# A change to a kernel

A Trainium2 kernel in Tile. Each change is traced through the code before it is run; then its result is given, and at the end why.

## The inputs

From the reference program:

~~~python
D_MODEL = 1024
BATCH = 1
SEQ = 1024
DEPTH = 1
CHUNK = 64
N_MIXERS = 2
N_SSM_LAYERS = (DEPTH + N_MIXERS - 1) // N_MIXERS
N_ATTN_LAYERS = DEPTH // N_MIXERS
SSM_EXPAND = 2
SSM_D_INNER = SSM_EXPAND * D_MODEL
SSM_HEAD_DIM = 64
SSM_HEADS = SSM_D_INNER // SSM_HEAD_DIM
SSM_GROUPS = 8
SSM_HPG = SSM_HEADS // SSM_GROUPS
SSM_STATE = 128
SSM_CONV = 4
SSM_CONV_DIM = SSM_D_INNER + 2 * SSM_GROUPS * SSM_STATE
SSM_IN_DIM = SSM_D_INNER + SSM_CONV_DIM + SSM_HEADS
DIFF_HEAD_DIM = 64
DIFF_HEADS = D_MODEL // (2 * DIFF_HEAD_DIM)
DIFF_V_DIM = 2 * DIFF_HEAD_DIM
Q_BLOCK = 128
FF_DIM = 4 * D_MODEL
DEEPNORM_ALPHA = (2 * DEPTH) ** 0.25
DEEPNORM_BETA = (8 * DEPTH) ** -0.25
EPS = 1e-5
kernel_name = "hybrid_ssd_diffattn_deepnorm_adaln"
_first_inputs = setup_inputs
_narrow_inputs = setup_inputs
~~~

The reference program's inputs, by name, type and shape:

~~~text
x: float32 [1, 1024, 1024]
c: float32 [1, 1024]
ada_w: float32 [1, 1024, 6144]
ada_b: float32 [1, 6144]
ln1_g: float32 [1, 1024]
ln1_b: float32 [1, 1024]
ln2_g: float32 [1, 1024]
ln2_b: float32 [1, 1024]
mlp_w1: float32 [1, 1024, 4096]
mlp_w2: float32 [1, 4096, 1024]
ssm_w_in: float32 [1, 1024, 6176]
ssm_conv_w: float32 [1, 4, 4096]
ssm_conv_b: float32 [1, 4096]
ssm_dt_bias: float32 [1, 32]
ssm_a_log: float32 [1, 32]
ssm_d: float32 [1, 32]
ssm_norm_w: float32 [1, 2048]
ssm_w_out: float32 [1, 2048, 1024]
attn_w_qkv: float32 [0, 1024, 3072]
attn_lq1: float32 [0, 64]
attn_lk1: float32 [0, 64]
attn_lq2: float32 [0, 64]
attn_lk2: float32 [0, 64]
attn_subln_w: float32 [0, 128]
attn_w_out: float32 [0, 1024, 1024]
~~~

## The kernel

This version passes the check below.

~~~python
import math
from contextlib import ExitStack
import concourse.bass as bass
import concourse.tile as tile
from concourse import mybir
from concourse.masks import make_identity
from concourse._compat import with_exitstack
F32 = mybir.dt.float32
F32R = mybir.dt.float32r
AF = mybir.ActivationFunctionType
ALU = mybir.AluOpType
PSUM = bass.MemoryType.PSUM
DRAM = bass.MemoryType.DRAM
P = 128
D = 1024
S = 1024
KT = D // P
NG = 8
HPG = 4
NH = 32
HD = 64
DI = 2048
FF = 4096
NF = FF // P
C = 128
NC = S // C
ALPHA = 2.0 ** 0.25
EPS = 1e-5
@with_exitstack
def trunk(ctx: ExitStack, tc: tile.TileContext, a: dict, out: bass.AP):
    nc = tc.nc
    vec, act, pool, pe, sp = nc.vector, nc.scalar, nc.gpsimd, nc.tensor, nc.sync
    dram = ctx.enter_context(tc.tile_pool(name="dram", bufs=1, space=DRAM))
    y_dram = [dram.tile([P, S], F32, name=f"y_dram{k}", tag=f"y_dram{k}") for k in range(DI // P)]
    a_dram = dram.tile([NC * NH, C], F32, name="a_dram")
    con = ctx.enter_context(tc.tile_pool(name="con", bufs=1))
    def const(shape, name, dt=F32):
        return con.tile(shape, dt, name=name, tag=name)
    phA = ExitStack()
    ca = phA.enter_context(tc.tile_pool(name="ca", bufs=1, reuse_waits="tile"))
    def consta(shape, name, dt=F32):
        return ca.tile(shape, dt, name=name, tag=name)
    c_sb = consta([P, KT], "c_sb")
    sp.dma_start(c_sb, a["c"])
    adab = consta([P, 6, KT], "adab")
    sp.dma_start(adab, a["ada_b_cols"])
    ident = const([P, P], "ident")
    make_identity(nc, ident)
    ones = consta([P, P], "ones")
    vec.memset(ones, 1.0)
    ones_r = consta([P, P], "ones_r", F32R)
    vec.tensor_copy(ones_r, ones)
    triu = consta([P, P], "triu")
    pool.affine_select(triu, ones, pattern=[[1, P]], compare_op=ALU.is_ge, fill=0.0, base=0, channel_multiplier=-1)
    trils = consta([P, P], "trils")
    pool.affine_select(trils, ones, pattern=[[-1, P]], compare_op=ALU.is_ge, fill=0.0, base=-1, channel_multiplier=1)
    ii = consta([2 * NH, NH], "ii")
    vec.tensor_copy(ii[0:NH, :], ident[0:NH, 0:NH])
    vec.tensor_copy(ii[NH:2 * NH, :], ident[NH:2 * NH, NH:2 * NH])
    eps_c = const([P, 1], "eps_c")
    vec.memset(eps_c, EPS)
    csil = consta([P, KT], "csil")
    act.activation(csil, c_sb, AF.Silu)
    mod2 = const([P, 2, KT], "mod2")
    g1b = const([P, D], "g1b")
    g2b = const([P, D], "g2b")
    ln1c = const([P, 2, KT], "ln1c")
    h2s = const([P, KT], "h2s")
    h2b = const([P, KT], "h2b")
    psm = ctx.enter_context(tc.tile_pool(name="psm", bufs=2, space=PSUM))
    mod1 = consta([P, KT, 2], "mod1")
    convw = consta([P, 32, 4], "convw")
    convb = consta([P, 32], "convb")
    dcol = consta([P, DI // P], "dcol")
    nwcol = consta([P, DI // P], "nwcol")
    dtb = consta([P, NH], "dtb")
    nega = consta([P, NH], "nega")
    dt = consta([P, NC, NH], "dt")
    acs = consta([P, NC, NH], "acs")
    wend = consta([P, NC, NH], "wend")
    dcb = consta([P, NC, NH], "dcb")
    hp = phA.enter_context(tc.tile_pool(name="hp", bufs=1, reuse_waits="tile"))
    hh = hp.tile([P, KT, S], F32R, name="hh", tag="hh")
    hl = hp.tile([P, KT, S], F32R, name="hl", tag="hl")
    wp = phA.enter_context(tc.tile_pool(name="wp", bufs=2, reuse_waits="tile"))
    queue = {}
    def load_behind(dst, src):
        with tc.issue_after(queue["head"]):
            sp.dma_start(dst, src)
    def split(src, hi, lo, e_hi, e_lo):
        if e_hi is act:
            act.copy(hi, src)
        else:
            e_hi.tensor_copy(hi, src)
        e_lo.tensor_tensor(lo, src, hi.bitcast(F32), op=ALU.subtract)
    def passes(xh, xl, wh, wl):
        return ((wh, xh), (wl, xh), (wh, xl))
    def load_w(t):
        raw = wp.tile([P, KT, P], F32, name="wraw", tag="wraw", bufs=4)
        load_behind(raw, a["w_in"][t])
        hi = wp.tile([P, KT, P], F32R, name="whi", tag="whi")
        lo = wp.tile([P, KT, P], F32R, name="wlo", tag="wlo")
        split(raw, hi, lo, act, pool)
        return hi, lo
    def proj(t):
        hi, lo = load_w(t)
        ps = psm.tile([P, 2, 512], F32, name="mm", tag="mm")
        for hf in range(2):
            ts = slice(hf * 512, hf * 512 + 512)
            for k in range(KT):
                for i, (w_, x_) in enumerate(((hi, hh), (lo, hh), (hi, hl))):
                    pe.matmul(ps[:, hf, :], lhsT=w_[:, k, :], rhs=x_[:, k, ts],
                              start=(k == 0 and i == 0), stop=(k == KT - 1 and i == 2))
        return ps
    def conv(ps, ct, dst, tmp=None):
        src = ps.rearrange("p a b -> p (a b)")
        if tmp is None:
            act.activation(dst, src, AF.Identity, scale=convw[:, ct, 3:4], bias=convb[:, ct:ct + 1])
        else:
            act.copy(tmp, src)
            src = tmp
            vec.tensor_scalar(dst, src, convw[:, ct, 3:4], convb[:, ct:ct + 1], op0=ALU.mult, op1=ALU.add)
        for j in range(1, 4):
            vec.scalar_tensor_tensor(dst[:, j:S], src[:, 0:S - j], convw[:, ct, 3 - j:4 - j], dst[:, j:S],
                                     op0=ALU.mult, op1=ALU.add)
        act.activation(dst, dst, AF.Silu)
    sbA = ExitStack()
    gp = sbA.enter_context(tc.tile_pool(name="gp", bufs=2, side="right", reuse_waits="tile"))
    hd = ExitStack()
    psh = hd.enter_context(tc.tile_pool(name="psh", bufs=1, space=PSUM))
    hdp = hd.enter_context(tc.tile_pool(name="hdp", bufs=2, reuse_waits="tile"))
    hring = gp.tile([P, 2, S], F32, name="hring", tag="zt", bufs=1)
    hps = [psm.tile([P, 2, 512], F32, name="mm", tag="mm") for _ in range(2)]
    hps.append(psh.tile([P, 2, 512], F32, name="mmh", tag="mmh"))
    for j in range(KT):
        ada = hdp.tile([P, KT, 2 * P], F32, name="ada", tag="ada", bufs=3)
        for q in range(4 if j == 0 else 1):
            n = 2 if j == 0 else KT
            sp.dma_start(ada[:, q * n:(q + 1) * n, :], a["ada_a"][j][:, q * n:(q + 1) * n, :])
        xt = hdp.tile([P, S], F32, name="xt", tag="xt", bufs=3)
        sp.dma_start(xt, a["xT"][j])
        wr = hdp.tile([P, 3 * P], F32, name="wr", tag="wr")
        queue["head"] = sp.dma_start(wr, a["w_head"][j]).ins
        if j == 0:
            sp.dma_start(convw, a["conv_w"])
            sp.dma_start(convb, a["conv_b"])
        wh = hdp.tile([P, 3 * P], F32R, name="wh", tag="wh")
        wl = hdp.tile([P, 3 * P], F32R, name="wl", tag="wl")
        split(wr, wh, wl, act, pool)
        acc = hdp.tile([P, 2, 2 * P], F32, name="macc", tag="macc")
        for k in range(KT):
            av_ = acc[:, k % 2, :]
            if k < 2:
                vec.tensor_scalar(av_, ada[:, k, :], csil[:, k:k + 1], None, op0=ALU.mult)
            else:
                vec.scalar_tensor_tensor(av_, ada[:, k, :], csil[:, k:k + 1], av_, op0=ALU.mult, op1=ALU.add)
        pm = psh.tile([P, 2], F32, name="pm", tag="pm", bufs=2)
        for i in range(2):
            for q in range(2):
                pe.matmul(pm[:, i:i + 1], lhsT=acc[:, q, i * P:(i + 1) * P], rhs=ones[:, 0:1],
                          start=(q == 0), stop=(q == 1))
        vec.tensor_scalar(mod1[:, j, 0:1], pm[:, 0:1], adab[:, 1, j:j + 1], 1.0, op0=ALU.add, op1=ALU.add)
        vec.tensor_scalar(mod1[:, j, 1:2], pm[:, 1:2], adab[:, 0, j:j + 1], None, op0=ALU.add)
        hf32 = hring[:, j % 2, :]
        act.activation(hh[:, j, :], xt, AF.Identity, scale=mod1[:, j, 0:1], bias=mod1[:, j, 1:2])
        act.activation(hf32, xt, AF.Identity, scale=mod1[:, j, 0:1], bias=mod1[:, j, 1:2])
        (vec if j % 2 == 0 else pool).tensor_tensor(hl[:, j, :], hf32, hh[:, j, :].bitcast(F32), op=ALU.subtract)
        for n in range(3):
            for hf in range(2):
                ts = slice(hf * 512, hf * 512 + 512)
                for i, (w_, x_) in enumerate(((wh, hh), (wl, hh), (wh, hl))):
                    pe.matmul(hps[n][:, hf, :], lhsT=w_[:, n * P:(n + 1) * P], rhs=x_[:, j, ts],
                              start=(j == 0 and i == 0), stop=(j == KT - 1 and i == 2))
    for dst, name in ((dcol, "d"), ):
        load_behind(dst[0:64, :], a["ssm_d"][0:1, :].partition_broadcast(64).squeeze(1))
        load_behind(dst[64:128, :], a["ssm_d"][1:2, :].partition_broadcast(64).squeeze(1))
    load_behind(nwcol, a["norm_w"])
    sp.dma_start(dtb, a["dt_bias"].partition_broadcast(P).squeeze(1))
    sp.dma_start(nega, a["a_log"].partition_broadcast(P).squeeze(1))
    load_behind(ln1c, a["ln1_cols"])
    wdr = hdp.tile([P, KT, NH], F32, name="wdr", tag="wdr", bufs=1)
    sp.dma_start(wdr, a["w_dt"])
    wd = hdp.tile([P, KT, 2 * NH], F32R, name="wd", tag="wd", bufs=1)
    split(wdr, wd[:, :, 0:NH], wd[:, :, NH:2 * NH], vec, vec)
    def new_group():
        return dict(
            B=gp.tile([P, S], F32, name="Bt", tag="Bt"),
            C=gp.tile([P, S], F32, name="Ct", tag="Ct"),
            x=gp.tile([P, 2, S], F32, name="xs", tag="xs"),
            y=[None, None],
        )
    groups = [new_group()]
    for ps, ct, dst in zip(hps, (16, 24, 0), (groups[0]["B"], groups[0]["C"], groups[0]["x"][:, 0, :])):
        conv(ps, ct, dst, hdp.tile([P, S], F32, name="ctmp", tag="ada", bufs=3))
    dtv = hdp.tile([2 * NH, S], F32, name="dtv", tag="xt", bufs=3)
    for hf in range(2):
        ts = slice(hf * 512, hf * 512 + 512)
        pd = psh.tile([2 * NH, 512], F32, name="pd", tag="pm", bufs=2)
        for k in range(KT):
            for i, x_ in enumerate((hh, hl)):
                pe.matmul(pd, lhsT=wd[:, k, :], rhs=x_[:, k, ts],
                          start=(k == 0 and i == 0), stop=(k == KT - 1 and i == 1))
        act.copy(dtv[:, ts], pd)
    pdt = psh.tile([P, NC, NH], F32, name="pdt", tag="pm", bufs=2)
    for c in range(NC):
        pe.matmul(pdt[:, c, :], lhsT=dtv[:, c * C:(c + 1) * C], rhs=ii, start=True, stop=True)
    scr = hdp.tile([P, 8, NC, NH], F32, name="scr", tag="ada", bufs=3)
    names = []
    def small(name):
        names.append(name)
        return scr[:, len(names) - 1]
    v = small("v")
    vec.tensor_tensor(v, pdt, dtb.unsqueeze(1).broadcast_to([P, NC, NH]), op=ALU.add)
    e = small("e")
    vec.scalar_tensor_tensor(e, v, -1.0, v, op0=ALU.mult, op1=ALU.max)
    act.activation(e, e, AF.Exp, scale=-1.0)
    den = small("den")
    vec.tensor_scalar(den, e, 2.0, None, op0=ALU.add)
    vec.reciprocal(den, den)
    vec.tensor_tensor(e, e, den, op=ALU.mult)
    s2 = small("s2")
    vec.tensor_tensor(s2, e, e, op=ALU.mult)
    pl = small("pl")
    vec.tensor_scalar(pl, s2, 1.0 / 15.0, None, op0=ALU.mult)
    for q in (13, 11, 9, 7, 5, 3):
        vec.scalar_tensor_tensor(pl, pl, 1.0 / q, s2, op0=ALU.add, op1=ALU.mult)
    vec.scalar_tensor_tensor(pl, pl, 1.0, e, op0=ALU.add, op1=ALU.mult)
    vec.tensor_scalar(v, v, 0.0, None, op0=ALU.max)
    vec.scalar_tensor_tensor(dt, pl, 2.0, v, op0=ALU.mult, op1=ALU.add)
    act.activation(nega, nega, AF.Exp)
    av = small("av")
    vec.scalar_tensor_tensor(av, dt, -1.0, nega.unsqueeze(1).broadcast_to([P, NC, NH]), op0=ALU.mult, op1=ALU.mult)
    avf = av.rearrange("p a b -> p (a b)")
    for lhs, dst, fn in ((triu, acs, AF.Copy), (trils, wend, AF.Exp), (ones, dcb, AF.Exp)):
        pa = psh.tile([P, NC * NH], F32, name="pa", tag="pm", bufs=2)
        pe.matmul(pa, lhsT=lhs, rhs=avf, start=True, stop=True)
        if fn == AF.Copy:
            vec.tensor_copy(dst.rearrange("p a b -> p (a b)"), pa)
        else:
            act.activation(dst.rearrange("p a b -> p (a b)"), pa, fn)
    acsf = acs.rearrange("p a b -> p (a b)")
    pat = psh.tile([P, 2, P], F32, name="pat", tag="pm", bufs=2)
    for i in range(2):
        pe.transpose(pat[:, i, :], acsf[:, i * P:(i + 1) * P], identity=ident)
    at = scr[:, 7].rearrange("p a b -> p (a b)").rearrange("p (i l) -> p i l", i=2)
    vec.tensor_copy(at, pat)
    sp.dma_start(a_dram.rearrange("(i p) l -> p i l", p=P), at)
    hd.close()
    ssp = sbA.enter_context(tc.tile_pool(name="ssp", bufs=2, reuse_waits="tile"))
    pss = sbA.enter_context(tc.tile_pool(name="pss", bufs=1, space=PSUM, reuse_waits="tile"))
    def ssd_chunk(g, c):
        G = groups[g]
        ts = slice(c * C, (c + 1) * C)
        hs = slice(g * HPG, (g + 1) * HPG)
        last = c == NC - 1
        if c % 4 == 0:
            G["y"][c // 4] = ssp.tile([P, 2, 512], F32, name="y", tag="y", bufs=3)
        yt = G["y"][c // 4]
        ar = ssp.tile([P, HPG, C], F32, name="ar", tag="ar")
        r0 = c * NH + g * HPG
        sp.dma_start(ar, a_dram[r0:r0 + HPG, :].partition_broadcast(P))
        px = pss.tile([P, 512], F32, name="px", tag="px")
        pe.transpose(px[:, 0:P], G["x"][:, 0, ts], identity=ident)
        pe.transpose(px[:, P:2 * P], G["x"][:, 1, ts], identity=ident)
        if not last:
            pe.transpose(px[:, 2 * P:3 * P], G["B"][:, ts], identity=ident)
        pe.matmul(px[:, 3 * P:4 * P], lhsT=G["B"][:, ts], rhs=G["C"][:, ts], start=True, stop=True)
        X = ssp.tile([P, HPG, HD], F32, name="X", tag="X")
        vec.tensor_tensor(X, px[:, 0:2 * P].rearrange("p (h d) -> p h d", h=HPG),
                          dt[:, c, hs].unsqueeze(2).broadcast_to([P, HPG, HD]), op=ALU.mult)
        cbm = ssp.tile([P, C], F32, name="cbm", tag="cbm")
        vec.tensor_tensor(cbm, px[:, 3 * P:4 * P], triu, op=ALU.mult)
        if not last:
            bt = ssp.tile([P, P], F32, name="bt", tag="bt")
            act.copy(bt, px[:, 2 * P:3 * P])
            xd = ssp.tile([P, HPG, HD], F32, name="xd", tag="xd")
            pool.tensor_tensor(xd, X, wend[:, c, hs].unsqueeze(2).broadcast_to([P, HPG, HD]), op=ALU.mult)
        dec = ssp.tile([P, HPG, C], F32, name="dec", tag="dec")
        for h in range(HPG):
            vec.tensor_scalar(dec[:, h, :], ar[:, h, :], acs[:, c, g * HPG + h:g * HPG + h + 1], 0.0,
                              op0=ALU.subtract, op1=ALU.min)
        act.activation(dec, dec, AF.Exp)
        vec.tensor_tensor(dec, dec, cbm.unsqueeze(1).broadcast_to([P, HPG, C]), op=ALU.mult)
        if c > 0:
            ea = ssp.tile([P, HPG, C], F32, name="ea", tag="ea")
            act.activation(ea, ar, AF.Exp)
            pool.tensor_tensor(ea, ea, G["C"][:, ts].unsqueeze(1).broadcast_to([P, HPG, C]), op=ALU.mult)
        py = pss.tile([P, 2, C], F32, name="py", tag="py")
        H = G.get("H")
        for j in range(2):
            for i in range(2):
                h = 2 * j + i
                pe.matmul(py[i * HD:(i + 1) * HD, j, :], lhsT=X[:, h, :], rhs=dec[:, h, :],
                          start=True, stop=(c == 0))
            if c > 0:
                for i in range(2):
                    h = 2 * j + i
                    pe.matmul(py[i * HD:(i + 1) * HD, j, :], lhsT=H[:, h, :], rhs=ea[:, h, :],
                              start=False, stop=True)
        for j in range(2):
            o = (c % 4) * C
            vec.scalar_tensor_tensor(yt[:, j, o:o + C], G["x"][:, j, ts], dcol[:, 2 * g + j:2 * g + j + 1],
                                     py[:, j, :], op0=ALU.mult, op1=ALU.add)
        if not last:
            pst = pss.tile([P, HPG, HD], F32, name="pst", tag="pst")
            pe.matmul(pst.rearrange("p h d -> p (h d)"), lhsT=bt, rhs=xd.rearrange("p h d -> p (h d)"),
                      start=True, stop=True)
            hn = ssp.tile([P, HPG, HD], F32, name="hn", tag="hn")
            if c == 0:
                vec.tensor_copy(hn, pst)
            else:
                vec.tensor_tensor(hn, H, dcb[:, c, hs].unsqueeze(2).broadcast_to([P, HPG, HD]), op=ALU.mult)
                vec.tensor_tensor(hn, hn, pst, op=ALU.add)
            G["H"] = hn
    def gate(g, T):
        G = groups[g]
        yt = G["y"][T]
        ts = slice(T * 512, T * 512 + 512)
        gt = yt
        pool.tensor_tensor(gt, yt, G["z"][:, :, ts], op=ALU.mult)
        s0 = ssp.tile([P, 512], F32, name="s0", tag="s0")
        s1 = ssp.tile([P, 512], F32, name="s1", tag="s1")
        act.activation(s0, gt[:, 0, :], AF.Square)
        sq = act.activation(s1, gt[:, 1, :], AF.Square)
        with tc.issue_after(sq.ins):
            act.preload_act_table_set("natural_log_exp_and_others")
        vec.tensor_tensor(s0, s0, s1, op=ALU.add)
        sh = ssp.tile([P, 512], F32R, name="sh", tag="sh")
        sl = ssp.tile([P, 512], F32R, name="sl", tag="sl")
        split(s0, sh, sl, vec, vec)
        pr = pss.tile([P, 512], F32, name="pr", tag="pr")
        pe.matmul(pr, lhsT=ones_r, rhs=sh, start=True, stop=False)
        pe.matmul(pr, lhsT=ones_r, rhs=sl, start=False, stop=True)
        m = ssp.tile([P, 512], F32, name="m", tag="s1")
        vec.tensor_scalar(m, pr, 1.0 / 256.0, EPS, op0=ALU.mult, op1=ALU.add)
        r = ssp.tile([P, 512], F32, name="r", tag="sl")
        act.activation(r, m, AF.Ln)
        act.activation(r, r, AF.Exp, scale=-0.5)
        q = ssp.tile([P, 512], F32, name="q", tag="s0")
        act.activation(q, r, AF.Square)
        vec.tensor_tensor(q, m, q, op=ALU.mult)
        vec.scalar_tensor_tensor(r, q, 3.0, r, op0=ALU.subtract, op1=ALU.mult)
        for j in range(2):
            vec.scalar_tensor_tensor(gt[:, j, :], gt[:, j, :], nwcol[:, 2 * g + j:2 * g + j + 1], r,
                                     op0=ALU.mult, op1=ALU.mult)
            sp.dma_start(y_dram[2 * g + j][:, ts], gt[:, j, :])
    def mods_block(b):
        acc = ssp.tile([P, 512], F32, name="mac", tag="mac", bufs=1)
        for kq in range(4):
            ad = ssp.tile([P, 2, 512], F32, name="adr", tag="adr", bufs=1)
            sp.dma_start(ad, a["ada_r"][b, kq])
            for i in range(2):
                k = kq * 2 + i
                if k == 0:
                    vec.tensor_scalar(acc, ad[:, 0, :], csil[:, 0:1], None, op0=ALU.mult)
                else:
                    vec.scalar_tensor_tensor(acc, ad[:, i, :], csil[:, k:k + 1], acc, op0=ALU.mult, op1=ALU.add)
        pm = pss.tile([P, 512], F32, name="pmr", tag="pr")
        if b < 4:
            for i in range(4):
                pe.matmul(pm[:, i:i + 1], lhsT=acc[:, i * P:(i + 1) * P], rhs=ones[:, 0:1], start=True, stop=True)
            w, o = b // 2, (b % 2) * 4
            vec.tensor_tensor(mod2[:, w, o:o + 4], pm[:, 0:4], adab[:, 3 + w, o:o + 4], op=ALU.add)
        else:
            pe.matmul(pm, lhsT=ones, rhs=acc, start=True, stop=True)
            dst = (g1b if b < 6 else g2b)[:, (b % 2) * 512:(b % 2) * 512 + 512]
            vec.tensor_tensor(dst, pm, dst, op=ALU.add)
    load_behind(g1b, a["ada_b_rows"][0:1, :].partition_broadcast(P).squeeze(1))
    load_behind(g2b, a["ada_b_rows"][1:2, :].partition_broadcast(P).squeeze(1))
    vec.tensor_scalar(nwcol, nwcol, -0.5, None, op0=ALU.mult)
    def emit_z(g, j):
        if j == 0:
            groups[g]["z"] = gp.tile([P, 2, S], F32, name="zt", tag="zt", bufs=1)
        ps = proj(2 * g + j)
        act.activation(groups[g]["z"][:, j, :], ps.rearrange("p a b -> p (a b)"), AF.Silu)
    work = []
    def pop(n):
        for _ in range(min(n, len(work))):
            work.pop(0)()
    debt = 0.0
    slots = []
    for g in range(NG):
        slots += [("B", g, 0), ("C", g, 0), ("x", g, 0), ("x", g, 1)]
        if g > 0:
            slots += [("z", g - 1, 0), ("z", g - 1, 1)]
    slots += [("z", NG - 1, 0), ("z", NG - 1, 1)]
    slots = slots[3:]
    for n, (kind, g, j) in enumerate(slots):
        if kind == "B":
            groups.append(new_group())
        if kind == "z":
            emit_z(g, j)
            if j == 1:
                work += [lambda g=g: gate(g, 0), lambda g=g: gate(g, 1)]
        else:
            base = {"B": 32 + g, "C": 40 + g, "x": 16 + 2 * g + j}[kind]
            ps = proj(base)
            conv(ps, base - 16, groups[g]["x"][:, j, :] if kind == "x" else groups[g][kind])
            if kind == "x" and j == 1:
                work += [lambda g=g, c=c: ssd_chunk(g, c) for c in range(NC)]
        if n % 5 == 0 and n // 5 < 8:
            mods_block(n // 5)
        debt += 2.0 if g == NG - 1 else 10.0 / 6.0
        pop(int(debt))
        debt -= int(debt)
    pop(len(work))
    sbA_close = sbA.close
    sbA_close()
    phA.close()
    ps2 = ctx.enter_context(tc.tile_pool(name="ps2", bufs=2, space=PSUM, reuse_waits="tile"))
    per = ctx.enter_context(tc.tile_pool(name="per", bufs=1, side="right", reuse_waits="tile"))
    h2h = per.tile([P, KT, S], F32R, name="h2h", tag="h2h")
    h2l = per.tile([P, KT, S], F32R, name="h2l", tag="h2l")
    res = per.tile([P, NC, D], F32, name="res", tag="res")
    def rstd_of(pl_, var, n, nm):
        m = pl_.tile([P, n], F32, name="rm" + nm, tag="rm" + nm)
        vec.tensor_scalar(m, var, EPS, None, op0=ALU.add)
        r = pl_.tile([P, n], F32, name="rr" + nm, tag="rr" + nm)
        act.activation(r, m, AF.Ln)
        act.activation(r, r, AF.Exp, scale=-0.5)
        q = pl_.tile([P, n], F32, name="rq" + nm, tag="rq" + nm)
        vec.tensor_tensor(q, r, r, op=ALU.mult)
        vec.tensor_tensor(q, q, m, op=ALU.mult)
        vec.tensor_scalar(q, q, -0.5, 1.5, op0=ALU.mult, op1=ALU.add)
        vec.tensor_tensor(r, r, q, op=ALU.mult)
        return r
    def stats(pl_, src, mv, nm):
        st = pl_.tile([P, 2, 6], F32, name="st" + nm, tag="st" + nm)
        for i in range(2):
            vec.bn_stats(st[:, i, :], src[:, i * 512:(i + 1) * 512])
        vec.bn_aggr(mv, st.rearrange("p a b -> p (a b)"))
    lnp = ctx.enter_context(tc.tile_pool(name="lnp", bufs=1, reuse_waits="tile"))
    lg = lnp.tile([P, D], F32, name="lg", tag="lg")
    lbb = lnp.tile([P, D], F32, name="lbb", tag="lbb")
    ob = ExitStack()
    ob_pool = ob.enter_context(tc.tile_pool(name="ob", bufs=2, side="right", reuse_waits="tile"))
    yp0 = ExitStack()
    yp0_pool = yp0.enter_context(tc.tile_pool(name="yp0", bufs=1, reuse_waits="tile"))
    vec.scalar_tensor_tensor(h2s, mod2[:, 1, :], 1.0, ln1c[:, 0, :], op0=ALU.add, op1=ALU.mult)
    vec.scalar_tensor_tensor(h2b, mod2[:, 1, :], 1.0, ln1c[:, 1, :], op0=ALU.add, op1=ALU.mult)
    vec.tensor_tensor(h2b, h2b, mod2[:, 0, :], op=ALU.add)
    def ln1(T, sts):
        mv = lnp.tile([P, 4, 2], F32, name="mv", tag="mv")
        for t in range(4):
            vec.bn_aggr(mv[:, t, :], sts[t].rearrange("p a b -> p (a b)"))
        r = rstd_of(lnp, mv[:, :, 1], 4, "1")
        for t in range(4):
            row = res[:, T * 4 + t, :]
            vec.tensor_scalar(row, row, mv[:, t, 0:1], r[:, t:t + 1], op0=ALU.subtract, op1=ALU.mult)
        ts = slice(T * 512, T * 512 + 512)
        for k in range(KT):
            if k % 2 == 0:
                pt = ps2.tile([P, 2, 512], F32, name="mm2", tag="mm2")
            for t in range(4):
                pe.transpose(pt[:, k % 2, t * P:(t + 1) * P], res[:, T * 4 + t, k * P:(k + 1) * P], identity=ident)
            h2 = lnp.tile([P, 512], F32, name="h2", tag="h2", bufs=2)
            act.activation(h2, pt[:, k % 2, :], AF.Identity, scale=h2s[:, k:k + 1], bias=h2b[:, k:k + 1])
            split(h2, h2h[:, k, ts], h2l[:, k, ts], vec, vec if k % 2 == 0 else pool)
    def residual(T):
        for t in range(4):
            row = res[:, T * 4 + t, :]
            vec.tensor_tensor(row, row, lg, op=ALU.mult)
            vec.tensor_tensor(row, row, lbb, op=ALU.add)
    KL = 2
    def y_tiles(T, k, yp):
        if T == 1 and k < KT:
            return h2h[:, k, 512:1024], h2l[:, k, 512:1024]
        return [yp.tile([P, 512], F32R, name=f"y{i}_{k}", tag=f"y{i}_{k}") for i in range(2)]
    def out_pass(T, Dh, yt, yp, sts):
        ds_ = slice(Dh * 512, Dh * 512 + 512)
        po = [psm.tile([P, 2, 512], F32, name="mm", tag="mm") if Dh == 0 else
              ps2.tile([P, 2, 512], F32, name="mm2", tag="mm2") for _ in range(2)]
        ws = []
        for k in range(16):
            wr = ob_pool.tile([P, 512], F32, name="owr", tag="owr", bufs=3)
            sp.dma_start(wr, a["w_out"][k][:, ds_])
            wh = ob_pool.tile([P, 512], F32R, name="owh", tag="owh", bufs=3)
            wl = ob_pool.tile([P, 512], F32R, name="owl", tag="owl", bufs=3)
            split(wr, wh, wl, act, pool)
            ws.append((wh, wl))
            if Dh == 0:
                yr = ob_pool.tile([P, 512], F32, name="yr", tag="yr")
                sp.dma_start(yr, y_dram[k][:, T * 512:T * 512 + 512])
                yt.append(y_tiles(T, k, yp))
                split(yr, yt[k][0], yt[k][1], act, vec)
            ks = [k] if k < 16 - KL else range(16 - KL, 16) if k == 15 else []
            for t in range(4):
                sl = slice(t * P, (t + 1) * P)
                for k_ in ks:
                    (wh_, wl_), (yh_, yl_) = ws[k_], yt[k_]
                    for i, (l_, r_) in enumerate(((yh_, wh_), (yh_, wl_), (yl_, wh_))):
                        pe.matmul(po[t // 2][:, t % 2, :], lhsT=l_[:, sl], rhs=r_,
                                  start=(k_ == 0 and i == 0), stop=(k_ == 15 and i == 2))
            if Dh == 0 and k % 4 == 0:
                t = T * 4 + k // 4
                sp.dma_start(res[:, t, :], a["x"][t])
        for t in range(4):
            tm = ob_pool.tile([P, 512], F32, name="tm", tag="tm", bufs=2)
            vec.tensor_tensor(tm, po[t // 2][:, t % 2, :], g1b[:, ds_], op=ALU.mult)
            row = res[:, T * 4 + t, ds_]
            vec.scalar_tensor_tensor(row, row, ALPHA, tm, op0=ALU.mult, op1=ALU.add)
            if Dh == 0:
                sts.append(lnp.tile([P, 2, 6], F32, name="st1", tag="st1", bufs=8))
            vec.bn_stats(sts[t][:, Dh, :], row)
    yt, sts = [], []
    out_pass(0, 0, yt, yp0_pool, sts)
    sp.dma_start(lg, a["ln_rows"][0:1, :].partition_broadcast(P).squeeze(1))
    sp.dma_start(lbb, a["ln_rows"][1:2, :].partition_broadcast(P).squeeze(1))
    vec.tensor_scalar(lg, lg, ALPHA, None, op0=ALU.mult)
    vec.tensor_scalar(lbb, lbb, ALPHA, None, op0=ALU.mult)
    out_pass(0, 1, yt, yp0_pool, sts)
    yp0.close()
    mpa = ctx.enter_context(tc.tile_pool(name="mpa", bufs=2, reuse_waits="tile"))
    def load1(f):
        w1r = mpa.tile([P, KT, P], F32, name="w1r", tag="w1r")
        sp.dma_start(w1r, a["w1"][f])
        wh = mpa.tile([P, KT, P], F32R, name="w1h", tag="w1h")
        wl = mpa.tile([P, KT, P], F32R, name="w1l", tag="w1l")
        split(w1r, wh, wl, act, pool)
        return wh, wl
    ln1(0, sts)
    residual(0)
    with tc.tile_pool(name="yp1", bufs=1, reuse_waits="tile") as yp1:
        yt, sts = [], []
        out_pass(1, 0, yt, yp1, sts)
        w1s = [load1(0), load1(1)]
        out_pass(1, 1, yt, yp1, sts)
    ob.close()
    mp = ctx.enter_context(tc.tile_pool(name="mp", bufs=2, reuse_waits="tile"))
    u = {}
    w2 = {}
    def load2(f, eng=vec):
        w2r = mp.tile([P, D], F32, name="w2r", tag="w2r")
        sp.dma_start(w2r, a["w2"][f])
        eng.tensor_tensor(w2r, w2r, g2b, op=ALU.mult)
        if f < NF - 1:
            w2h = mp.tile([P, D], F32R, name="w2h", tag="w2h", bufs=3)
            w2l = mp.tile([P, D], F32R, name="w2l", tag="w2l", bufs=3)
        else:
            w2h = mpa.tile([P, D], F32R, name="w1h", tag="w1h")
            w2l = mpa.tile([P, D], F32R, name="w1l", tag="w1l")
        split(w2r, w2h, w2l, act, pool)
        w2[f] = (w2h, w2l)
    def up(f, w1, halves):
        wh, wl = w1
        n = len(halves)
        ps = psm.tile([P, 2, 512], F32, name="mm", tag="mm")
        for hf in halves:
            ts = slice(hf * 512, hf * 512 + 512)
            for k in range(KT):
                for i, (w_, x_) in enumerate(((wh, h2h), (wl, h2h), (wh, h2l))):
                    pe.matmul(ps[:, hf, :], lhsT=w_[:, k, :], rhs=x_[:, k, ts],
                              start=(k == 0 and i == 0), stop=(k == KT - 1 and i == 2))
        if halves[0] == 0:
            pl_, tg = (mp, ("uh", "ul")) if f < NF - 1 else (mpa, ("w1h", "w1l"))
            u[f] = [pl_.tile([P, S], F32R, name=t_, tag=t_, bufs=3 if f < NF - 1 else 2) for t_ in tg]
        r = mp.tile([P, S], F32, name="r", tag="r")
        cs = slice(halves[0] * 512, halves[-1] * 512 + 512)
        act.activation(r[:, cs], ps[:, halves[0]:halves[-1] + 1, :].rearrange("p a b -> p (a b)"), AF.Relu)
        vec.tensor_tensor(r[:, cs], r[:, cs], r[:, cs], op=ALU.mult)
        split(r[:, cs], u[f][0][:, cs], u[f][1][:, cs], act, vec)
    def down(fs, toks, final=False):
        for t in toks:
            sl = slice(t * P, (t + 1) * P)
            po = ps2.tile([P, 2, 512], F32, name="mm2", tag="mm2")
            for n, f in enumerate(fs):
                (uh, ul), (w2h, w2l) = u[f], w2[f]
                for Dh in range(2):
                    ds_ = slice(Dh * 512, Dh * 512 + 512)
                    for i, (l_, r_) in enumerate(((uh, w2h), (uh, w2l), (ul, w2h))):
                        pe.matmul(po[:, Dh, :], lhsT=l_[:, sl], rhs=r_[:, ds_],
                                  start=(n == 0 and i == 0), stop=(n == len(fs) - 1 and i == 2))
            row = res[:, t, :]
            vec.tensor_tensor(row, row, po.rearrange("p a b -> p (a b)"), op=ALU.add)
            if final:
                mv = mp.tile([P, 2], F32, name="mv2", tag="mv2")
                stats(mp, row, mv, "2")
                r = rstd_of(mp, mv[:, 1:2], 1, "2")
                if t % 2 == 0 and t < NC - 2:
                    mr = mp.tile([P, 1], F32, name="mr", tag="mr")
                    vec.scalar_tensor_tensor(mr, mv[:, 0:1], -1.0, r, op0=ALU.mult, op1=ALU.mult)
                    act.activation(row, row, AF.Identity, scale=r, bias=mr)
                    pool.tensor_tensor(row, row, lg, op=ALU.mult)
                    pool.tensor_tensor(row, row, lbb, op=ALU.add)
                else:
                    vec.scalar_tensor_tensor(row, row, mv[:, 0:1], lg, op0=ALU.subtract, op1=ALU.mult)
                    vec.scalar_tensor_tensor(row, row, r, lbb, op0=ALU.mult, op1=ALU.add)
                sp.dma_start(out[t], row)
    def load(f):
        w = load1(f)
        load2(f)
        return w
    both, lo4, hi4 = (0, 1), range(4), range(4, 8)
    ln1(1, sts)
    load2(0, pool)
    load2(1, pool)
    up(0, w1s[0], (0,))
    up(1, w1s[1], (0,))
    down((0, 1), lo4)
    up(0, w1s[0], (1,))
    up(1, w1s[1], (1,))
    residual(1)
    sp.dma_start(lg, a["ln_rows"][2:3, :].partition_broadcast(P).squeeze(1))
    sp.dma_start(lbb, a["ln_rows"][3:4, :].partition_broadcast(P).squeeze(1))
    up(2, load(2), both)
    down((0, 1), hi4)
    for f in range(3, NF):
        up(f, load(f), both)
        if f % 2 == 0 and f < NF - 2:
            down((f - 2, f - 1), range(NC))
    down((NF - 4, NF - 3, NF - 2, NF - 1), range(NC), final=True)
def kernel(**inputs):
    import numpy as np
    import concourse.bacc as _bacc
    import concourse.tile as _tile
    from concourse import mybir as _mybir
    from concourse.bass_utils import run_bass_kernel_spmd as _run
    g = {k: np.asarray(v) for k, v in inputs.items()}
    x = g["x"][0]
    ada_w, ada_b = g["ada_w"][0], g["ada_b"][0].reshape(6, D)
    aw = ada_w.reshape(KT, P, 6, D)
    ada_a = aw[:, :, [1, 0], :].reshape(KT, P, 2, KT, P).transpose(3, 1, 0, 2, 4).reshape(KT, P, KT, 2 * P)
    ada_r = aw[:, :, [3, 4, 2, 5], :].reshape(4, 2, P, 8, 512).transpose(3, 0, 2, 1, 4)
    w_in = g["ssm_w_in"][0]
    wt = w_in[:, :6144].reshape(KT, P, 48, P).transpose(2, 1, 0, 3)
    arrays = {
        "xT": x.T.reshape(KT, P, S),
        "x": x.reshape(NC, P, D),
        "c": g["c"][0].reshape(KT, P).T,
        "ada_a": ada_a,
        "ada_r": ada_r,
        "ada_b_cols": ada_b.reshape(6, KT, P).transpose(2, 0, 1),
        "ada_b_rows": ada_b[[2, 5]],
        "w_in": wt,
        "w_head": wt[[32, 40, 16]].transpose(2, 1, 0, 3).reshape(KT, P, 3 * P),
        "w_dt": w_in[:, 6144:].reshape(KT, P, NH).transpose(1, 0, 2),
        "conv_w": g["ssm_conv_w"][0].reshape(4, 32, P).transpose(2, 1, 0),
        "conv_b": g["ssm_conv_b"][0].reshape(32, P).T,
        "ssm_d": g["ssm_d"][0].reshape(16, 2).T,
        "norm_w": g["ssm_norm_w"][0].reshape(16, P).T,
        "dt_bias": g["ssm_dt_bias"][0].reshape(1, NH),
        "a_log": g["ssm_a_log"][0].reshape(1, NH),
        "w_out": g["ssm_w_out"][0].reshape(16, P, D),
        "ln1_cols": np.stack([g["ln1_g"][0], g["ln1_b"][0]]).reshape(2, KT, P).transpose(2, 0, 1),
        "ln_rows": np.stack([g["ln1_g"][0], g["ln1_b"][0], g["ln2_g"][0], g["ln2_b"][0]]),
        "w1": g["mlp_w1"][0].reshape(KT, P, NF, P).transpose(2, 1, 0, 3),
        "w2": g["mlp_w2"][0].reshape(NF, P, D),
    }
    nc = _bacc.Bacc("TRN2", target_bir_lowering=False, num_devices=1)
    feeds, aps = {}, {}
    for name, arr in arrays.items():
        arr = np.ascontiguousarray(arr)
        feeds[f"in_{name}_dram"] = arr
        aps[name] = nc.dram_tensor(f"in_{name}_dram", arr.shape, _mybir.dt.from_np(arr.dtype), kind="ExternalInput").ap()
    out = nc.dram_tensor("out_0_dram", (NC, P, D), F32, kind="ExternalOutput").ap()
    with _tile.TileContext(nc, schedule_with_timeline_sim=True) as tc:
        trunk(tc, aps, out)
    r = _run(nc, [feeds], core_ids=[0])
    return r.results[0]["out_0_dram"].reshape(1, S, D)
~~~

## The check

Each version is built for the chip and then run in the instruction-level simulator with its race detector on. The run must end, and the outputs must be finite and agree with the reference within bounds. A version can fail by a data race, a semaphore race, a deadlock, NaN or inf, wrong values, a read of memory that it has not written, or a refusal by the build. The simulator fills memory that was never written with NaN and refuses most reads of bytes that still belong to an earlier tile. Tile gives a tile its slot at its first write; tiles of one tag take their slots in the order in which the code first writes them, while other ready work may be reordered; a deadlock over slots is found when the kernel is built.

## Change 1, to the kernel above

~~~diff
--- before.py
+++ after.py
@@ -41,9 +41,9 @@
     def consta(shape, name, dt=F32):
         return ca.tile(shape, dt, name=name, tag=name)
     c_sb = consta([P, KT], "c_sb")
-    sp.dma_start(c_sb, a["c"])
+    act.dma_start(c_sb, a["c"])
     adab = consta([P, 6, KT], "adab")
-    sp.dma_start(adab, a["ada_b_cols"])
+    act.dma_start(adab, a["ada_b_cols"])
     ident = const([P, P], "ident")
     make_identity(nc, ident)
     ones = consta([P, P], "ones")
@@ -54,9 +54,9 @@
     pool.affine_select(triu, ones, pattern=[[1, P]], compare_op=ALU.is_ge, fill=0.0, base=0, channel_multiplier=-1)
     trils = consta([P, P], "trils")
     pool.affine_select(trils, ones, pattern=[[-1, P]], compare_op=ALU.is_ge, fill=0.0, base=-1, channel_multiplier=1)
-    ii = consta([2 * NH, NH], "ii")
-    vec.tensor_copy(ii[0:NH, :], ident[0:NH, 0:NH])
-    vec.tensor_copy(ii[NH:2 * NH, :], ident[NH:2 * NH, NH:2 * NH])
+    ii = consta([P, NH], "ii")
+    for i in range(4):
+        vec.tensor_copy(ii[i * NH:(i + 1) * NH, :], ident[i * NH:(i + 1) * NH, i * NH:(i + 1) * NH])
     eps_c = const([P, 1], "eps_c")
     vec.memset(eps_c, EPS)
     csil = consta([P, KT], "csil")
@@ -84,15 +84,16 @@
     hl = hp.tile([P, KT, S], F32R, name="hl", tag="hl")
     wp = phA.enter_context(tc.tile_pool(name="wp", bufs=2, reuse_waits="tile"))
     queue = {}
-    def load_behind(dst, src):
-        with tc.issue_after(queue["head"]):
+    def load_behind(dst, src, what="head"):
+        with tc.issue_after(queue[what]):
             sp.dma_start(dst, src)
+    def high(src, hi, eng):
+        return (act.copy if eng is act else eng.tensor_copy)(hi, src)
+    def low(src, hi, lo, eng):
+        eng.tensor_tensor(lo, src, hi.bitcast(F32), op=ALU.subtract)
     def split(src, hi, lo, e_hi, e_lo):
-        if e_hi is act:
-            act.copy(hi, src)
-        else:
-            e_hi.tensor_copy(hi, src)
-        e_lo.tensor_tensor(lo, src, hi.bitcast(F32), op=ALU.subtract)
+        high(src, hi, e_hi)
+        low(src, hi, lo, e_lo)
     def passes(xh, xl, wh, wl):
         return ((wh, xh), (wl, xh), (wh, xl))
     def load_w(t):
@@ -132,7 +133,8 @@
     hring = gp.tile([P, 2, S], F32, name="hring", tag="zt", bufs=1)
     hps = [psm.tile([P, 2, 512], F32, name="mm", tag="mm") for _ in range(2)]
     hps.append(psh.tile([P, 2, 512], F32, name="mmh", tag="mmh"))
-    for j in range(KT):
+    pd = psh.tile([4 * NH, 512], F32, name="pd", tag="pd")
+    def head_mod(j):
         ada = hdp.tile([P, KT, 2 * P], F32, name="ada", tag="ada", bufs=3)
         for q in range(4 if j == 0 else 1):
             n = 2 if j == 0 else KT
@@ -141,9 +143,19 @@
         sp.dma_start(xt, a["xT"][j])
         wr = hdp.tile([P, 3 * P], F32, name="wr", tag="wr")
         queue["head"] = sp.dma_start(wr, a["w_head"][j]).ins
-        if j == 0:
+        if j == 2:
             sp.dma_start(convw, a["conv_w"])
             sp.dma_start(convb, a["conv_b"])
+        if j == 0:
+            wdr = gp.tile([P, KT, NH], F32, name="wdr", tag="Bt")
+            sp.dma_start(wdr, a["w_dt"])
+            wd = hdp.tile([P, KT, 6 * NH], F32R, name="wd", tag="wd", bufs=1)
+            zeros = consta([P, 2 * NH], "zeros")
+            pool.memset(zeros, 0.0)
+            for q in (0, 4):
+                pool.tensor_copy(wd[:, :, q * NH:(q + 2) * NH], zeros.unsqueeze(1).broadcast_to([P, KT, 2 * NH]))
+            split(wdr, wd[:, :, 2 * NH:3 * NH], wd[:, :, 3 * NH:4 * NH], vec, vec)
+            queue["wd"] = wd
         wh = hdp.tile([P, 3 * P], F32R, name="wh", tag="wh")
         wl = hdp.tile([P, 3 * P], F32R, name="wl", tag="wl")
         split(wr, wh, wl, act, pool)
@@ -154,23 +166,39 @@
                 vec.tensor_scalar(av_, ada[:, k, :], csil[:, k:k + 1], None, op0=ALU.mult)
             else:
                 vec.scalar_tensor_tensor(av_, ada[:, k, :], csil[:, k:k + 1], av_, op0=ALU.mult, op1=ALU.add)
-        pm = psh.tile([P, 2], F32, name="pm", tag="pm", bufs=2)
+        pm = psh.tile([P, 2], F32, name="pm", tag="pm")
         for i in range(2):
             for q in range(2):
-                pe.matmul(pm[:, i:i + 1], lhsT=acc[:, q, i * P:(i + 1) * P], rhs=ones[:, 0:1],
-                          start=(q == 0), stop=(q == 1))
+                mm_ = pe.matmul(pm[:, i:i + 1], lhsT=acc[:, q, i * P:(i + 1) * P], rhs=ones[:, 0:1],
+                                start=(q == 0), stop=(q == 1))
+        queue["pm"] = mm_.ins
         vec.tensor_scalar(mod1[:, j, 0:1], pm[:, 0:1], adab[:, 1, j:j + 1], 1.0, op0=ALU.add, op1=ALU.add)
         vec.tensor_scalar(mod1[:, j, 1:2], pm[:, 1:2], adab[:, 0, j:j + 1], None, op0=ALU.add)
         hf32 = hring[:, j % 2, :]
         act.activation(hh[:, j, :], xt, AF.Identity, scale=mod1[:, j, 0:1], bias=mod1[:, j, 1:2])
         act.activation(hf32, xt, AF.Identity, scale=mod1[:, j, 0:1], bias=mod1[:, j, 1:2])
-        (vec if j % 2 == 0 else pool).tensor_tensor(hl[:, j, :], hf32, hh[:, j, :].bitcast(F32), op=ALU.subtract)
+        (vec if j % 2 == 0 or j == KT - 1 else pool).tensor_tensor(hl[:, j, :], hf32, hh[:, j, :].bitcast(F32), op=ALU.subtract)
+        return wh, wl
+    def head_mm(j, w, lo):
+        wh, wl = w
+        wd = queue["wd"]
         for n in range(3):
             for hf in range(2):
                 ts = slice(hf * 512, hf * 512 + 512)
-                for i, (w_, x_) in enumerate(((wh, hh), (wl, hh), (wh, hl))):
+                for w_, x_ in (((wh, hl), ) if lo else ((wh, hh), (wl, hh))):
                     pe.matmul(hps[n][:, hf, :], lhsT=w_[:, n * P:(n + 1) * P], rhs=x_[:, j, ts],
-                              start=(j == 0 and i == 0), stop=(j == KT - 1 and i == 2))
+                              start=(j == 0 and w_ is wh and not lo), stop=(j == KT - 1 and lo))
+        for hf in range(2):
+            pe.matmul(pd, lhsT=wd[:, j, (2 - 2 * hf) * NH:(6 - 2 * hf) * NH],
+                      rhs=(hl if lo else hh)[:, j, hf * 512:hf * 512 + 512],
+                      start=(j == 0 and not lo and hf == 0), stop=(j == KT - 1 and lo and hf == 1))
+    w = head_mod(0)
+    for j in range(KT):
+        head_mm(j, w, False)
+        nxt = head_mod(j + 1) if j + 1 < KT else None
+        with tc.issue_after(queue["pm"]):
+            head_mm(j, w, True)
+        w = nxt
     for dst, name in ((dcol, "d"), ):
         load_behind(dst[0:64, :], a["ssm_d"][0:1, :].partition_broadcast(64).squeeze(1))
         load_behind(dst[64:128, :], a["ssm_d"][1:2, :].partition_broadcast(64).squeeze(1))
@@ -178,10 +206,6 @@
     sp.dma_start(dtb, a["dt_bias"].partition_broadcast(P).squeeze(1))
     sp.dma_start(nega, a["a_log"].partition_broadcast(P).squeeze(1))
     load_behind(ln1c, a["ln1_cols"])
-    wdr = hdp.tile([P, KT, NH], F32, name="wdr", tag="wdr", bufs=1)
-    sp.dma_start(wdr, a["w_dt"])
-    wd = hdp.tile([P, KT, 2 * NH], F32R, name="wd", tag="wd", bufs=1)
-    split(wdr, wd[:, :, 0:NH], wd[:, :, NH:2 * NH], vec, vec)
     def new_group():
         return dict(
             B=gp.tile([P, S], F32, name="Bt", tag="Bt"),
@@ -192,18 +216,12 @@
     groups = [new_group()]
     for ps, ct, dst in zip(hps, (16, 24, 0), (groups[0]["B"], groups[0]["C"], groups[0]["x"][:, 0, :])):
         conv(ps, ct, dst, hdp.tile([P, S], F32, name="ctmp", tag="ada", bufs=3))
-    dtv = hdp.tile([2 * NH, S], F32, name="dtv", tag="xt", bufs=3)
-    for hf in range(2):
-        ts = slice(hf * 512, hf * 512 + 512)
-        pd = psh.tile([2 * NH, 512], F32, name="pd", tag="pm", bufs=2)
-        for k in range(KT):
-            for i, x_ in enumerate((hh, hl)):
-                pe.matmul(pd, lhsT=wd[:, k, :], rhs=x_[:, k, ts],
-                          start=(k == 0 and i == 0), stop=(k == KT - 1 and i == 1))
-        act.copy(dtv[:, ts], pd)
-    pdt = psh.tile([P, NC, NH], F32, name="pdt", tag="pm", bufs=2)
+    dtv = hdp.tile([4 * NH, 512], F32, name="dtv", tag="xt", bufs=3)
+    act.copy(dtv, pd)
+    pdt = psh.tile([P, NC, NH], F32, name="pdt", tag="pm")
     for c in range(NC):
-        pe.matmul(pdt[:, c, :], lhsT=dtv[:, c * C:(c + 1) * C], rhs=ii, start=True, stop=True)
+        rows = slice(c // 4 * 2 * NH, (c // 4 + 1) * 2 * NH)
+        pe.matmul(pdt[:, c, :], lhsT=dtv[rows, (c % 4) * C:(c % 4 + 1) * C], rhs=ii[rows, :], start=True, stop=True)
     scr = hdp.tile([P, 8, NC, NH], F32, name="scr", tag="ada", bufs=3)
     names = []
     def small(name):
@@ -232,14 +250,14 @@
     vec.scalar_tensor_tensor(av, dt, -1.0, nega.unsqueeze(1).broadcast_to([P, NC, NH]), op0=ALU.mult, op1=ALU.mult)
     avf = av.rearrange("p a b -> p (a b)")
     for lhs, dst, fn in ((triu, acs, AF.Copy), (trils, wend, AF.Exp), (ones, dcb, AF.Exp)):
-        pa = psh.tile([P, NC * NH], F32, name="pa", tag="pm", bufs=2)
+        pa = psh.tile([P, NC * NH], F32, name="pa", tag="pm")
         pe.matmul(pa, lhsT=lhs, rhs=avf, start=True, stop=True)
         if fn == AF.Copy:
             vec.tensor_copy(dst.rearrange("p a b -> p (a b)"), pa)
         else:
             act.activation(dst.rearrange("p a b -> p (a b)"), pa, fn)
     acsf = acs.rearrange("p a b -> p (a b)")
-    pat = psh.tile([P, 2, P], F32, name="pat", tag="pm", bufs=2)
+    pat = psh.tile([P, 2, P], F32, name="pat", tag="pm")
     for i in range(2):
         pe.transpose(pat[:, i, :], acsf[:, i * P:(i + 1) * P], identity=ident)
     at = scr[:, 7].rearrange("p a b -> p (a b)").rearrange("p (i l) -> p i l", i=2)
@@ -274,7 +292,7 @@
             bt = ssp.tile([P, P], F32, name="bt", tag="bt")
             act.copy(bt, px[:, 2 * P:3 * P])
             xd = ssp.tile([P, HPG, HD], F32, name="xd", tag="xd")
-            pool.tensor_tensor(xd, X, wend[:, c, hs].unsqueeze(2).broadcast_to([P, HPG, HD]), op=ALU.mult)
+            vec.tensor_tensor(xd, X, wend[:, c, hs].unsqueeze(2).broadcast_to([P, HPG, HD]), op=ALU.mult)
         dec = ssp.tile([P, HPG, C], F32, name="dec", tag="dec")
         for h in range(HPG):
             vec.tensor_scalar(dec[:, h, :], ar[:, h, :], acs[:, c, g * HPG + h:g * HPG + h + 1], 0.0,
@@ -455,7 +473,8 @@
                 pe.transpose(pt[:, k % 2, t * P:(t + 1) * P], res[:, T * 4 + t, k * P:(k + 1) * P], identity=ident)
             h2 = lnp.tile([P, 512], F32, name="h2", tag="h2", bufs=2)
             act.activation(h2, pt[:, k % 2, :], AF.Identity, scale=h2s[:, k:k + 1], bias=h2b[:, k:k + 1])
-            split(h2, h2h[:, k, ts], h2l[:, k, ts], vec, vec if k % 2 == 0 else pool)
+            queue["h2"] = high(h2, h2h[:, k, ts], vec).ins
+            low(h2, h2h[:, k, ts], h2l[:, k, ts], vec if k % 2 == 0 else pool)
     def residual(T):
         for t in range(4):
             row = res[:, T * 4 + t, :]
@@ -473,16 +492,27 @@
         ws = []
         for k in range(16):
             wr = ob_pool.tile([P, 512], F32, name="owr", tag="owr", bufs=3)
-            sp.dma_start(wr, a["w_out"][k][:, ds_])
-            wh = ob_pool.tile([P, 512], F32R, name="owh", tag="owh", bufs=3)
-            wl = ob_pool.tile([P, 512], F32R, name="owl", tag="owl", bufs=3)
-            split(wr, wh, wl, act, pool)
-            ws.append((wh, wl))
+            queue["w"] = sp.dma_start(wr, a["w_out"][k][:, ds_]).ins
             if Dh == 0:
                 yr = ob_pool.tile([P, 512], F32, name="yr", tag="yr")
                 sp.dma_start(yr, y_dram[k][:, T * 512:T * 512 + 512])
+            wh = ob_pool.tile([P, 512], F32R, name="owh", tag="owh", bufs=3)
+            wl = ob_pool.tile([P, 512], F32R, name="owl", tag="owl", bufs=3)
+            hi_eng = vec if T == 0 and Dh == 0 and k < 3 else act
+            if T == 1 and Dh == 1:
+                vec.tensor_tensor(wr, wr, g1b[:, ds_], op=ALU.mult)
+            high(wr, wh, hi_eng)
+            if Dh == 0:
                 yt.append(y_tiles(T, k, yp))
-                split(yr, yt[k][0], yt[k][1], act, vec)
+                first = high(yr, yt[k][0], hi_eng)
+            if hi_eng is vec:
+                with tc.issue_after(first.ins):
+                    low(wr, wh, wl, vec)
+            else:
+                low(wr, wh, wl, pool)
+            if Dh == 0:
+                low(yr, yt[k][0], yt[k][1], vec)
+            ws.append((wh, wl))
             ks = [k] if k < 16 - KL else range(16 - KL, 16) if k == 15 else []
             for t in range(4):
                 sl = slice(t * P, (t + 1) * P)
@@ -493,10 +523,12 @@
                                   start=(k_ == 0 and i == 0), stop=(k_ == 15 and i == 2))
             if Dh == 0 and k % 4 == 0:
                 t = T * 4 + k // 4
-                sp.dma_start(res[:, t, :], a["x"][t])
+                load_behind(res[:, t, :], a["x"][t], "w")
         for t in range(4):
-            tm = ob_pool.tile([P, 512], F32, name="tm", tag="tm", bufs=2)
-            vec.tensor_tensor(tm, po[t // 2][:, t % 2, :], g1b[:, ds_], op=ALU.mult)
+            tm = po[t // 2][:, t % 2, :]
+            if not (T == 1 and Dh == 1):
+                tm = ob_pool.tile([P, 512], F32, name="tm", tag="tm", bufs=2)
+                vec.tensor_tensor(tm, po[t // 2][:, t % 2, :], g1b[:, ds_], op=ALU.mult)
             row = res[:, T * 4 + t, ds_]
             vec.scalar_tensor_tensor(row, row, ALPHA, tm, op0=ALU.mult, op1=ALU.add)
             if Dh == 0:
@@ -504,11 +536,11 @@
             vec.bn_stats(sts[t][:, Dh, :], row)
     yt, sts = [], []
     out_pass(0, 0, yt, yp0_pool, sts)
-    sp.dma_start(lg, a["ln_rows"][0:1, :].partition_broadcast(P).squeeze(1))
-    sp.dma_start(lbb, a["ln_rows"][1:2, :].partition_broadcast(P).squeeze(1))
+    out_pass(0, 1, yt, yp0_pool, sts)
+    load_behind(lg, a["ln_rows"][0:1, :].partition_broadcast(P).squeeze(1), "w")
+    load_behind(lbb, a["ln_rows"][1:2, :].partition_broadcast(P).squeeze(1), "w")
     vec.tensor_scalar(lg, lg, ALPHA, None, op0=ALU.mult)
     vec.tensor_scalar(lbb, lbb, ALPHA, None, op0=ALU.mult)
-    out_pass(0, 1, yt, yp0_pool, sts)
     yp0.close()
     mpa = ctx.enter_context(tc.tile_pool(name="mpa", bufs=2, reuse_waits="tile"))
     def load1(f):
@@ -557,8 +589,12 @@
         r = mp.tile([P, S], F32, name="r", tag="r")
         cs = slice(halves[0] * 512, halves[-1] * 512 + 512)
         act.activation(r[:, cs], ps[:, halves[0]:halves[-1] + 1, :].rearrange("p a b -> p (a b)"), AF.Relu)
-        vec.tensor_tensor(r[:, cs], r[:, cs], r[:, cs], op=ALU.mult)
-        split(r[:, cs], u[f][0][:, cs], u[f][1][:, cs], act, vec)
+        early = halves == (0,)
+        if early:
+            act.activation(r[:, cs], r[:, cs], AF.Square)
+        else:
+            vec.tensor_tensor(r[:, cs], r[:, cs], r[:, cs], op=ALU.mult)
+        split(r[:, cs], u[f][0][:, cs], u[f][1][:, cs], act, pool if early else vec)
     def down(fs, toks, final=False):
         for t in toks:
             sl = slice(t * P, (t + 1) * P)
~~~

### Trace

1. Hunks, in order.
   - `c_sb` and `adab` loads move to the ACT queue. `ii` becomes [128,32], with four diagonal blocks of `ident`.
   - `load_behind` gains a key, and `split` becomes `high` plus `low`.
   - `pd` becomes one PSUM tile [128,512] under its own tag. Tag `pm` drops from two buffers to one.
   - The head loop becomes `head_mod`/`head_mm`. `wdr` moves to gp tag `Bt`, `wd` widens to 6*NH with zero flanks, and `zeros` is new in `ca`.
   - `dtv` becomes [128,512]. `pdt` matmuls use 64-row slices of `dtv` and `ii`.
   - `xd` moves to VectorE.
   - `out_pass` reorders its loads and splits, scales `wr` by `g1b` for T=1, Dh=1, and reads PSUM directly as `tm`. The `lg`/`lbb` loads move later.
   - `up` squares on ACT and subtracts on Pool when `halves == (0,)`.

2. PSUM in the head. `psm` takes 2 buffers × 2 banks = 4. `mmh` takes 2, `pd` 1 and `pm` 1, so 8 of 8 banks are used. After `hd.close()`, `pss` takes px, py, pst and pr beside the 4 of `psm`. It fits.

3. SBUF in the head, bytes per partition.
   - con: 512+32+64+4096+4096+64+32+32 = 8928.
   - ca: 7616 for the old set (`ii` still costs 128) + 256 for `zeros` = 7872.
   - hp: 65536. wp: 16384+8192+8192 = 32768. gp: 8192+8192+8192+16384 = 40960.
   - hdp: ada 24576, xt 12288, wr/wh/wl 9216, macc 4096, wd 8*192*4 = 6144, together 56320.
   - Total 212384. The Trainium skill's SBUF page leaves about 208 KiB on trn2, about 212,800 bytes, so about 400 bytes remain. Tight, yet inside; any private scratch of `make_identity` is not printed.

4. Does `wd` give the right sums? Zeros go into columns 0:64 and 128:192, hi into 64:96, lo into 96:128. For hf=0, `(2 - 2 * hf) * NH:(6 - 2 * hf) * NH` is 64:192: rows 0-63 of `pd` get data and rows 64-127 get zero. For hf=1 it is 0:128: rows 64-127 get tokens 512-1023. All 192 columns are written before the first read.

5. Accumulation flags. `pd` starts only at j=0, hi, hf=0, which covers all 128 partitions and 512 columns. The hf=1 matmul then adds onto written elements. The last is j=7, lo, hf=1. For `hps`, each (n, hf) has its own bank; it starts at j=0 with wh/hh and stops at j=7 in the lo pass. Each bank holds one group, so no start clears another's partial sum.

6. Can the head deadlock? At j=0, `head_mm(0, hi)` runs, then `head_mod(1)`, then lo matmuls behind `pm` of j=1. `wh` has two slots: the write for j=2 needs `head_mm(0, lo)` finished, which needs `pm(1)`, which needs ada(1), csil, `ones` and the `pm` slot freed by the mod1 reads of j=0. Nothing there waits for wh(2). At j=7 `queue["pm"]` is still j=7's own matmul, already traced. No cycle.

7. Is `wdr` under tag `Bt` safe? It is written first, its only readers are the two `split` instructions, and groups[0]["B"] takes the second slot. groups[1]["B"] needs the first, freed once `low` has read it. `convw` now loads at j=2, long before `conv`.

8. `pdt`, by values. For c=0..3, rows 0:64, token columns c*128 of tokens 0-511; for c=4..7, rows 64:128. `ii[rows]` stacks two identities, so hi and lo rows add: `h*(w_hi+w_lo)`. Values agree with the old form, and lhsT and rhs share their start partition.

9. `pdt`, by PSUM. Do all eight matmuls still use the same rows of the array? Formerly `dtv` had only rows 0-63. Now `rows = slice(c // 4 * 2 * NH, ...)` puts c=3 on array rows 0-63 and c=4 on rows 64-127: two row tiles. Both write `pdt[:, c, :]`, and [8,32] fp32 is 1024 bytes, hence one bank and all four quadrants. The columns are disjoint (96:128 and 128:160), but the Trainium skill's PSUM page says different row tiles may not access one bank at the same time and leaves it to software; at four or more fp32 columns it reports a collision. Each matmul here writes 32 columns.

10. Does anything order c=3 before c=4? Both depend on the one `act.copy(dtv, pd)` and on `ii`; neither reads the other's output. Tile gives two TensorE instructions queue order alone, which does not suffice across row tiles. Issue order does not end c=3's writes before c=4 starts on other sub-arrays: the Trainium skill's TensorE page describes row-tiled matmuls starting about 4 ns apart. No line separates them, so this suspicion stays open as a bank conflict.

11. `out_pass`. For T=0, Dh=0, k<3, `first` is the VectorE high of `yr`, so `issue_after(first.ins)` has a same-engine predecessor. It is always bound, since `hi_eng is vec` implies Dh=0. For T=1, Dh=1 `wr` columns are multiplied by `g1b[:, ds_]` before the split, which equals scaling the product columns. The final op then has one PSUM input, `tm`, and one SBUF input, `row`, which is legal.

12. `lg` and `lbb` load and scale after `out_pass(0, 1)` and before `residual(0)`, their first reader. `load_behind(..., "w")` follows a SP DMA on the same queue. `queue["h2"]` is never read.

13. `up` with (0,): ACT squares in place after Relu, then Pool subtracts SBUF operands; no PSUM operand reaches Pool. `xd` on VectorE has only SBUF inputs.

14. Weighing. Values, banks, space and slots close. What remains is step 10: consecutive matmuls from row tiles 0 and 64 into one `pdt` bank with no wait. The doubt is whether the race detector treats TensorE queue order as sufficient; if it does, the version should pass. The forecast is a PSUM bank conflict at `pdt`, c=3 against c=4.

Verdict before the run: it fails with a data race (chance of passing: 46 in 100).

### Result

The version failed with a data race.

~~~text
PsumBankConflict: PSUM bank conflict (core 0): PE WRITE(pdt_602) and the earlier PE WRITE(pdt_602) both use PSUM bank 7, partitions 0-31, and nothing orders them: the earlier instruction is PE instruction #224 and engine PE is only synchronized with PE instructions through #208. PSUM collision: two Tensor Engine matmuls from different row tiles (stationary operands at SBUF partitions 0 and 64, tiling mode 64x128) write the same PSUM bank quadrant (partitions 0-127 and 0-127) without ordering. The PE array runs different row tiles of one tiling mode concurrently; on trn2 this is NRT error 1004 (PSUM_COLLISION) at 4 or more fp32 columns per matmul and silently wrong sums at 1-2 columns.
Prior Instruction I-606 :  PE Matmult out=[dt.float32@pdt_602_set+96:[[256, 128], [1, 32]]] in=[dt.float32@ii_97_set:[[32, 64], [1, 32]], dt.float32@dtv_600_set+384:[[512, 64], [1, 128]]] start_tensor_calc=True stop_tensor_calc=True tile_size=(64, 128) tile_position=(0, 0) 
Current Instruction I-607 :  PE Matmult out=[dt.float32@pdt_602_set+128:[[256, 128], [1, 32]]] in=[dt.float32@ii_97_set+2048:[[32, 64], [1, 32]], dt.float32@dtv_600_set+32768:[[512, 64], [1, 128]]] start_tensor_calc=True stop_tensor_calc=True tile_size=(64, 128) tile_position=(64, 0) 
~~~

## Trying a fix

Steps 9 and 10 found it: I-606 is c=3 at tile position (0, 0), offset 96, I-607 is c=4 at (64, 0), offset 128, both in `pdt_602`, bank 7. PE #224 lies past the synchronised #208. Each row tile needs its own bank; tag `pd` offers one once `act.copy(dtv, pd)` has read it.

~~~diff
--- before.py
+++ after.py
@@ -219,8 +219,8 @@
     dtv = hdp.tile([4 * NH, 512], F32, name="dtv", tag="xt", bufs=3)
     act.copy(dtv, pd)
-    pdt = psh.tile([P, NC, NH], F32, name="pdt", tag="pm")
+    pdt = [psh.tile([P, NC // 2, NH], F32, name=f"pdt{i}", tag=t_) for i, t_ in enumerate(("pm", "pd"))]
     for c in range(NC):
         rows = slice(c // 4 * 2 * NH, (c // 4 + 1) * 2 * NH)
-        pe.matmul(pdt[:, c, :], lhsT=dtv[rows, (c % 4) * C:(c % 4 + 1) * C], rhs=ii[rows, :], start=True, stop=True)
+        pe.matmul(pdt[c // 4][:, c % 4, :], lhsT=dtv[rows, (c % 4) * C:(c % 4 + 1) * C], rhs=ii[rows, :], start=True, stop=True)
     scr = hdp.tile([P, 8, NC, NH], F32, name="scr", tag="ada", bufs=3)
     names = []
@@ -229,5 +229,6 @@
         return scr[:, len(names) - 1]
     v = small("v")
-    vec.tensor_tensor(v, pdt, dtb.unsqueeze(1).broadcast_to([P, NC, NH]), op=ALU.add)
+    for i in range(2):
+        vec.tensor_tensor(v[:, 4 * i:4 * i + 4, :], pdt[i], dtb.unsqueeze(1).broadcast_to([P, NC // 2, NH]), op=ALU.add)
     e = small("e")
     vec.scalar_tensor_tensor(e, v, -1.0, v, op0=ALU.mult, op1=ALU.max)
~~~

Chunks 0-3 write only the `pm` bank from row tile 0, chunks 4-7 only the `pd` bank from row tile 64, so no bank sees both. PSUM stays at 8 banks and SBUF is unchanged. The second tile waits for the copy out of `pd`, which its matmuls need anyway, so no cycle arises. The two adds fill all eight chunks of `v`. The remaining risk is a fault later in the change that this stop hid; none was found. Chance of passing: 89 in 100.

The patched version passed the check.

The run confirms that moving chunks 4-7 to their own bank removes the conflict, and that the values hold; the patched version was not run on a chip. The patch cures the fault. The wait for `act.copy(dtv, pd)` adds no order, since the matmuls read `dtv`. It gives up only the single add into `v`, now two. No other printed place shows two row tiles in one bank; `py` is split over output partitions.

## Why change 1 failed

The deciding rule is in the Trainium skill's PSUM page: matmuls of different row tiles may not access one bank at once, and TensorE queue order does not separate them, even at disjoint columns.

Before the change every `pdt` matmul read `dtv` and `ii` from partition 0, so all eight used one row tile and queue order was enough.

A chip would be harmed too: the page puts the collision at 4 or more fp32 columns per matmul, and each matmul here writes 32.

The trace in hindsight. Steps 9 and 10 decided it and hold. Step 14's doubt, "whether the race detector treats TensorE queue order as sufficient", is settled: across row tiles it does not.

Step 3's total was recounted: 8928+7872+65536+32768+40960+56320 = 212384, about 400 below about 212,800. It left `make_identity` scratch open as unprinted, and the build reached simulation.

Step 4's "All 192 columns are written before the first read" holds: 64+32+32+64. Step 8's values are borne out by the patched version, which keeps the same row slices and passed.

To carry over. When a change slices matmul operands at different start partitions to pack data, list the row tile of each matmul and check that different row tiles of one tiling mode never write the same PSUM bank quadrant without a wait or an explicit drain, even at disjoint columns.
